# A change to a kernel

A Trainium2 kernel in Tile. Each change is traced through the code before it is run; then its result is given, and at the end why.

## The inputs

From the reference program:

~~~python
D_MODEL = 2048
BATCH = 1
SEQ = 256
DEPTH = 1
N_MEM = 256
EPS = 1e-6
NEG = -1e30
POOL_WINDOWS = (2, 4, 8, 16)
POOL_GROUPS = 4
POOL_GW = D_MODEL // 8
POOL_W = POOL_GROUPS * POOL_GW
SWA_CONFIGS = ((128, 1), (512, 4), (2048, 16))
SWA_GROUPS = 3
SWA_HPG = 4
SWA_HEADS = SWA_GROUPS * SWA_HPG
HEAD_DIM = 128
SWA_QKV = SWA_HEADS * HEAD_DIM
SWA_OUT = SWA_HPG * HEAD_DIM
BLK = 128
GLA_HEADS = 4
GLA_DK = D_MODEL // 16
GLA_DV = D_MODEL // 8
GLA_K = GLA_HEADS * GLA_DK
GLA_V = GLA_HEADS * GLA_DV
GLA_RANK = 16
GLA_TAU = 16.0
GLA_CHUNK = 64
MEM_HEADS = 4
MEM_W = MEM_HEADS * HEAD_DIM
N_BRANCH = 4
IN_SPLITS = (POOL_W, POOL_W,
             SWA_QKV, SWA_QKV, SWA_QKV, SWA_OUT,
             GLA_K, GLA_K, GLA_V, GLA_V, GLA_RANK,
             MEM_W, MEM_W,
             N_BRANCH * D_MODEL)
D_IN = sum(IN_SPLITS)
kernel_name = 'hybrid_pool_dilswa_gla_mem_block'
_drawn_inputs = setup_inputs
def setup_inputs(seed: int = 0) -> dict:
    key = jax.random.key(seed)
    ks = jax.random.split(key, 20)
    f32 = jnp.float32
    nrm = lambda k, shape, scale: (jax.random.normal(k, shape, f32) * scale)
    return {
        'x': nrm(ks[0], (BATCH, SEQ, D_MODEL), 1.0),
        'mem': nrm(ks[1], (BATCH, N_MEM, D_MODEL), 1.0),
        'g_pre': 1.0 + nrm(ks[2], (DEPTH, D_MODEL), 0.05),
        'g_post': 1.0 + nrm(ks[3], (DEPTH, D_MODEL), 0.05),
        'g_mem': 1.0 + nrm(ks[4], (DEPTH, D_MODEL), 0.05),
        'w_in': nrm(ks[5], (DEPTH, D_MODEL, D_IN), D_MODEL ** -0.5),
        'b_merge': nrm(ks[6], (DEPTH, N_BRANCH, D_MODEL), 0.1),
        'w_pool': nrm(ks[7], (DEPTH, POOL_GROUPS, POOL_GW, POOL_GW), POOL_GW ** -0.5),
        'pool_scale': 1.0 + nrm(ks[8], (DEPTH, POOL_W), 0.05),
        'w_alpha': nrm(ks[9], (DEPTH, GLA_RANK, GLA_K), GLA_RANK ** -0.5),
        'b_alpha': nrm(ks[10], (DEPTH, GLA_K), 0.1),
        'g_gla': 1.0 + nrm(ks[11], (DEPTH, GLA_V), 0.05),
        'w_mem_kv': nrm(ks[12], (DEPTH, D_MODEL, 2 * MEM_W), D_MODEL ** -0.5),
        'w_br_pool': nrm(ks[13], (DEPTH, POOL_W, D_MODEL), POOL_W ** -0.5),
        'w_br_swa': nrm(ks[14], (DEPTH, SWA_OUT, D_MODEL), SWA_OUT ** -0.5),
        'w_br_gla': nrm(ks[15], (DEPTH, GLA_V, D_MODEL), GLA_V ** -0.5),
        'w_br_mem': nrm(ks[16], (DEPTH, MEM_W, D_MODEL), MEM_W ** -0.5),
        'w_out': nrm(ks[17], (DEPTH, D_MODEL, D_MODEL), D_MODEL ** -0.5),
    }
def setup_inputs(seed=0):
    import zlib
    import numpy as np
    out = dict(_drawn_inputs(seed))
    spreads = {}
    factors = {}
    for name, (base, spread) in spreads.items():
        noise = np.random.default_rng([zlib.crc32(name.encode()), seed]).standard_normal(out[name].shape)
        drawn = base * np.exp(spread * noise) if base else spread * noise
        out[name] = __import__('jax').numpy.asarray(drawn.astype(out[name].dtype))
    for name, factor in factors.items():
        out[name] = (out[name] * factor).astype(out[name].dtype)
    return out
~~~

## The kernel

This version passes the check below. Parts that the changes do not touch are left out, as marked.

~~~python
from contextlib import ExitStack
import concourse.bass as bass
import concourse.tile as tile
from concourse import mybir
from concourse.masks import make_identity
from concourse._compat import with_exitstack
F32 = mybir.dt.float32
R = mybir.dt.float32r
AF = mybir.ActivationFunctionType
ALU = mybir.AluOpType
AX = mybir.AxisListType
P = 128
D = 2048
T = 256
KT = D // P
EPS = 1e-6
DH = 128
SCALE = DH ** -0.5
NEG = -1e30
POOL_WINDOWS = (2, 4, 8, 16)
SWA = ((128, 1), (512, 4), (2048, 16))
SLOPES = [2.0 ** (-8.0 * (h + 1) / 12) for h in range(12)]
CHUNK = 64
TAU = 16.0
CV_BLOCKS = ((0, 348), (348, 346), (694, 346))
NB_HILO = 5
NB_E8 = 13
NB_C4 = 9
NB_C2 = 7
GATE_SHARE = 1.4
@with_exitstack
def kernel_body(ctx, tc, ins, out):
    nc = tc.nc
    ten, vec, act, pool, sync = nc.tensor, nc.vector, nc.scalar, nc.gpsimd, nc.sync
    cst = ctx.enter_context(tc.tile_pool(name="cst", bufs=1))
    wp = ctx.enter_context(tc.tile_pool(name="wp", bufs=1))
    big = ctx.enter_context(tc.tile_pool(name="big", bufs=1))
    ps = ctx.enter_context(tc.tile_pool(name="ps", bufs=1, space=bass.MemoryType.PSUM))
    dram = ctx.enter_context(tc.tile_pool(name="dram", bufs=1, space=bass.MemoryType.DRAM))
    def e8(name, shape, dt=F32):
        return big.tile(shape, dt, tag="e8", bufs=NB_E8, name=name)
    def c4(name, shape, dt=F32):
        return big.tile(shape, dt, tag="c4", bufs=NB_C4, name=name)
    def c2(name, shape, dt=F32):
        return big.tile(shape, dt, tag="c2", bufs=NB_C2, name=name)
    def sm(name, shape):
        return ps.tile(shape, F32, tag="sm", bufs=2, name=name)
    def acc(name, shape):
        return ps.tile(shape, F32, tag="acc", bufs=2, name=name)
    def seven(name):
        return ps.tile([P, 512], F32, tag="seven", bufs=4, name=name)
    def spill(name, shape, dt):
        return dram.tile(shape, dt, name=name)
    def tiny(name, shape, bufs=4):
        return big.tile(shape, F32, tag="tiny", bufs=bufs, name=name)
    queue = []
    last_split = [None, None]
    pinned = [False]
    def behind():
        stack = ExitStack()
        for i in last_split:
            stack.enter_context(tc.issue_after(i))
        return stack
    def step(gen):
        if not pinned[0]:
            return next(gen, True)
        with behind():
            return next(gen, True)
    rate = [1]
    def pull(n):
        n *= rate[0]
        while n > 0 and queue:
            if step(queue[0][1]):
                queue.pop(0)
            else:
                n -= 1
    def drain(name):
        while any(q[0] == name for q in queue):
            try:
                next(queue[0][1])
            except StopIteration:
                queue.pop(0)
    gate_stream = [None]
    credit = [0.0]
    def gates(work):
        if gate_stream[0] is None:
            return
        credit[0] += GATE_SHARE * work
        while credit[0] > 0 and gate_stream[0] is not None:
            try:
                credit[0] -= next(gate_stream[0])
            except StopIteration:
                gate_stream[0] = None
    vecs = cst.tile([P, 52], F32, name="vecs")
    act.dma_start(vecs[:], ins["vecs"])
    ones = cst.tile([P, P], F32, name="ones")
    pool.memset(ones[:], 1.0)
    warm = cst.tile([P, 2], F32, name="warm")
    act.activation(warm[:], ones[:, 0:2], AF.Tanh)
    cold = sm("cold", [P, P])
    for _ in range(10):
        ten.matmul(cold[:], lhsT=ones[:], rhs=ones[:], start=True, stop=True)
    g_pre, g_mem = vecs[:, 0:16], vecs[:, 16:32]
    b_alpha, g_gla, p_scale = vecs[:, 32:36], vecs[:, 36:44], vecs[:, 44:52]
    ident = cst.tile([P, P], F32, name="ident")
    make_identity(nc, ident[:])
    half = cst.tile([P, 2], F32, name="half")
    pool.memset(half[:], -0.5)
    raw_count = [0]
    def new_raw():
        raw_count[0] += 1
        return e8(f"raw{raw_count[0]}", [P, 2048])
    def load_raw(src, n):
        raw = new_raw()
        sync.dma_start(raw[:, :n], src[:, :n])
        return raw
    def split_w(raw_ap, n, name):
        hi = wp.tile([P, 1024], R, tag="hi", bufs=NB_HILO, name=name + "h")
        lo = wp.tile([P, 1024], R, tag="lo", bufs=NB_HILO, name=name + "l")
        last_split[0] = act.activation(hi[:, :n], raw_ap, AF.Copy).ins
        last_split[1] = vec.tensor_tensor(lo[:, :n], raw_ap, hi[:, :n].bitcast(F32), op=ALU.subtract).ins
        return hi, lo
    def mm3(o, sh, sl, wh, wl, start=False, stop=False, again=False):
        ten.matmul(o, lhsT=sh, rhs=wh, start=start, stop=False, skip_group_check=again)
        ten.matmul(o, lhsT=sh, rhs=wl, start=False, stop=False, skip_group_check=again)
        ten.matmul(o, lhsT=sl, rhs=wh, start=False, stop=stop, skip_group_check=again)
    def a_block(name, units, stat, nw, evac, load=None, per_split=None, other=False, late=None):
        accs = [seven(f"{name}a{t}") if other else acc(f"{name}a{t}", [P, 512]) for t in range(2)]
        nk = 4 * len(units)
        for u, src in enumerate(units):
            raw = load_raw(src, 4 * nw) if load is None else load(u, src)
            nk_s = max(1, 1024 // nw) if per_split is None else per_split(u)
            for hf in range(4 // nk_s):
                hi, lo = split_w(raw[:, hf * nk_s * nw : (hf + 1) * nk_s * nw], nk_s * nw, f"{name}{u}{hf}")
                if late is not None:
                    with behind():
                        late()
                    late = None
                for t in range(2):
                    ts = slice(t * P, (t + 1) * P)
                    for kk in range(nk_s):
                        k = 4 * u + nk_s * hf + kk
                        ws = slice(kk * nw, (kk + 1) * nw)
                        sh, sl = stat(k)
                        mm3(accs[t][:, :nw], sh[:, ts], sl[:, ts], hi[:, ws], lo[:, ws], k == 0, k == nk - 1)
                if hf % 2 == 0:
                    pull(1)
                gates(nk_s * 6 * (nw / 2.4 + 14) * 1e-3)
            pull(1)
        def finish():
            for t in range(2):
                evac(t, accs[t][:, :nw])
        return finish
    def b_split(name, src):
        raw = load_raw(src, 2048)
        return [split_w(raw[:, hf * 1024 : (hf + 1) * 1024], 1024, f"{name}{hf}") for hf in range(2)]
    def b_unit(name, src, mov, evac, ready=None):
        a = acc(f"{name}a", [P, 512])
        if ready is None:
            raw = load_raw(src, 2048)
        for hf in range(2):
            hi, lo = ready[hf] if ready else split_w(raw[:, hf * 1024 : (hf + 1) * 1024], 1024, f"{name}{hf}")
            for kk in range(8):
                k = 8 * hf + kk
                ws = slice(kk * P, (kk + 1) * P)
                mh, _ = mov(k)
                ten.matmul(a[:], lhsT=hi[:, ws], rhs=mov.both(k), start=(k == 0), stop=False)
                ten.matmul(a[:, :T], lhsT=lo[:, ws], rhs=mh, start=False, stop=(k == KT - 1))
            if hf == 0:
                pull(1)
                gates(2.8)
        if pinned[0]:
            with behind():
                evac(name, a)
        else:
            evac(name, a)
        pull(1)
        gates(2.8)
    def two_sums(name, a, dst, scale=1.0):
        part = c2(f"{name}s", [P, T])
        act.activation(part[:], a[:, T:], AF.Copy, scale=scale)
        if scale == 1.0:
            vec.tensor_tensor(dst, a[:, :T], part[:], op=ALU.add)
        else:
            vec.scalar_tensor_tensor(dst, a[:, :T], scale, part[:], op0=ALU.mult, op1=ALU.add)
    def plain_evac(dst, scale=1.0):
        return lambda name, a: two_sums(name, a, dst, scale)
    def silu2_evac(dst):
        def evac(name, a):
            xg = c2(f"{name}x", [P, T])
            two_sums(name, a, xg[:])
            th = c2(f"{name}t", [P, T])
            act.activation(th[:], xg[:], AF.Tanh, scale=0.5)
            vec.scalar_tensor_tensor(dst, th[:], 1.0, xg[:], op0=ALU.add, op1=ALU.mult)
        return evac
    def put_hilo(hi, lo, full):
        act.activation(hi, full, AF.Copy)
        vec.tensor_tensor(lo, full, hi.bitcast(F32), op=ALU.subtract)
    def hilo_tiles(name):
        hl = [e8(f"{name}hl{i}", [P, 4, 2, T], R) for i in range(4)]
        def at(k):
            return hl[k // 4][:, k % 4, 0, :], hl[k // 4][:, k % 4, 1, :]
        at.both = lambda k: hl[k // 4][:, k % 4]
        at.four = lambda c, i: hl[c][:, :, i, :]
        return at
    def squares(total, dst, src, c):
        act.activation(dst, src, AF.Square)
        if c == 0:
            vec.tensor_tensor(total[:], dst[:, 0:2], dst[:, 2:4], op=ALU.add)
        else:
            vec.tensor_tensor(dst[:, 0:2], dst[:, 0:2], dst[:, 2:4], op=ALU.add)
            vec.tensor_tensor(total[:], total[:], dst[:, 0:2], op=ALU.add)
    def inv_rms_col(name, total, col):
        pc = sm(f"{name}pc", [P, 2, 2])
        for t in range(2):
            for i in range(2):
                ten.matmul(pc[:, t, :], lhsT=total[:, i, t * P : (t + 1) * P], rhs=ones[:, 0:2],
                           start=(i == 0), stop=(i == 1))
        vec.tensor_scalar(col, pc[:, :, 0], 1.0 / D, EPS, op0=ALU.mult, op1=ALU.add)
        pool.tensor_tensor(col, col, half[:], op=ALU.pow)
    def inv_rms_row(name, col):
        dg = c2(f"{name}dg", [P, T])
        for t in range(2):
            vec.tensor_scalar(dg[:, t * P : (t + 1) * P], ident[:], col[:, t : t + 1], None, op0=ALU.mult)
        yield
        pr = sm(f"{name}pr", [P, T])
        ten.matmul(pr[:], lhsT=ones[:], rhs=dg[:], start=True, stop=True)
        row = c2(f"{name}row", [P, T])
        vec.tensor_copy(row[:], pr[:])
        rows[name] = row
    rows = {}
    msq = c2("msq", [P, 2, T])
    mcol = cst.tile([P, 2], F32, name="mcol")
    kv = {}
    def m_norm():
        yield from inv_rms_row("m", mcol)
        yield
        km, vm = kv["k"], kv["v"]
        with behind():
            for t in range(2):
                act.activation(vm[:, t, :], vm[:, t, :], AF.Copy, scale=mcol[:, t : t + 1])
        yield
        for h in range(4):
            vec.tensor_tensor(km[:, h, :], km[:, h, :], rows["m"][:], op=ALU.mult)
        yield
    h_at = hilo_tiles("x")
    xsq = c2("xsq", [P, 2, T])
    xcol = cst.tile([P, 2], F32, name="xcol")
    xn = []
    def x_prep():
        yield
        for c in range(4):
            xn.append(c4(f"xn{c}", [P, 4, T]))
            sync.dma_start(xn[c][:], ins["xT"][:, 4 * c : 4 * c + 4, :])
            squares(xsq, c4(f"xs{c}", [P, 4, T])[:], xn[c][:], c)
            yield
        inv_rms_col("x", xsq, xcol[:])
        yield
        yield from inv_rms_row("x", xcol)
        yield
        for c in range(4):
# ... lines 262 to 270 left out
    def mem_chunk(c):
        hl = e8(f"mhl{c}", [P, 4, 2, T], R)
        rawx = c4(f"mr{c}", [P, 4, T])
        rv, rk = new_raw(), new_raw()
        wv = ins["w_vm"][0, c]
        wk = ins["w_km"][:, :, 512 * c : 512 * c + 512].rearrange("h p c -> p h c")
        if c == 0:
# ... lines 278 to 281 left out
            sync.dma_start(rv[:, 1024:2048], wv[:, 1024:2048])
        else:
            sync.dma_start(rawx[:], ins["memT"][:, 4 * c : 4 * c + 4, :])
            sync.dma_start(rv[:], wv)
        sync.dma_start(rk[:].rearrange("p (h c) -> p h c", h=4), wk)
        for i in range(4):
            g = g_mem[:, 4 * c + i : 4 * c + i + 1]
            act.activation(hl[:, i, 0, :], rawx[:, i, :], AF.Copy, scale=g)
            vec.scalar_tensor_tensor(hl[:, i, 1, :], rawx[:, i, :], g, hl[:, i, 0, :].bitcast(F32),
                                     op0=ALU.mult, op1=ALU.subtract)
        n = 512 if c == 0 else 1024
        for j in range(2048 // n):
            hi, lo = split_w(rv[:, j * n : (j + 1) * n], n, f"vm{c}{j}")
# ... lines 295 to 302 left out
        if c == 3:
            vm = kv["v"] = c4("vm", [P, 2, 512])
            for t in range(2):
                act.activation(vm[:, t, :], vm_acc[t][:], AF.Copy)
        squares(msq, rawx[:], rawx[:], c)
        for j in range(2):
            hi, lo = split_w(rk[:, 1024 * j : 1024 * j + 1024], 1024, f"km{c}{j}")
            if c == 3 and j == 1:
                ahead["cq0"] = b_split("cq0", ins["w_cqk"][0])
                pinned[0] = True
            for i in range(2):
                a = km_acc[2 * j + i]
                for k in range(4):
                    ws = slice(i * 512 + k * P, i * 512 + (k + 1) * P)
                    ten.matmul(a[:], lhsT=hi[:, ws], rhs=hl[:, k], start=(c == 0 and k == 0), stop=False)
                    ten.matmul(a[:, :T], lhsT=lo[:, ws], rhs=hl[:, k, 0, :], start=False, stop=(c == 3 and k == 3))
            pull(1)
    mem_chunk(0)
    queue.append(("xprep", x_prep()))
    for c in range(1, 4):
        mem_chunk(c)
    def km_evac():
        km = kv["k"] = c4("km", [P, 4, T])
        for h in range(4):
            two_sums(f"km{h}", km_acc[h], km[:, h, :])
            yield
        inv_rms_col("m", msq, mcol[:])
        yield
    drain("xprep")
    quarter = [e8(f"quarter{i}", [P, 2, 8, P], R) for i in range(4)]
    def quarter_prep():
        t0, t1 = slice(0, P), slice(P, T)
        for c in range(2):
            ks = slice(4 * c, 4 * c + 4)
            s = [c2(f"qs{c}{i}", [P, 4, P]) for i in range(4)]
            a11, a12, a21, a22 = xn[c][:, :, t0], xn[c + 2][:, :, t0], xn[c][:, :, t1], xn[c + 2][:, :, t1]
            for i, p, q in ((0, a21, a22), (1, a11, s[0][:]), (2, a21, a11), (3, a12, s[1][:])):
                vec.tensor_tensor(s[i][:], p, q, op=ALU.subtract)
                put_hilo(quarter[i][:, 0, ks, :], quarter[i][:, 1, ks, :], s[i][:])
                yield
    def quart(i, kk):
        return quarter[i][:, 0, kk, :], quarter[i][:, 1, kk, :]
    def tok(t, k):
        sh, sl = h_at(k)
        return sh[:, t * P : (t + 1) * P], sl[:, t * P : (t + 1) * P]
    brow = cst.tile([48, 512], R, name="brow")
    sel = cst.tile([48, 24], R, name="sel")
    walpha = cst.tile([16, 512], F32, name="walpha")
    big_cst = cst.tile([P, 1344], F32, name="big_cst")
    def bias_prep():
        pool.tensor_copy(walpha[:, 0:1], xcol[0:16, 0:1])
        pool.tensor_copy(big_cst[:, 0:1], xcol[:, 0:1])
        pool.dma_start(walpha[:], ins["w_alpha"])
        pool.dma_start(big_cst[:], ins["consts"])
        raw = c2("braw", [48, 512])
        pool.memset(raw[:], 0.0)
        rows = ins["b_merge"].rearrange("b (j c) -> (b j) c", c=512)
        pool.dma_start(raw[0:16, :], rows)
        pool.dma_start(raw[32:48, :], rows)
        act.activation(brow[:], raw[:], AF.Copy)
        vec.tensor_tensor(brow[32:48, :], raw[32:48, :], brow[32:48, :].bitcast(F32), op=ALU.subtract)
        one = c2("bsel", [48, 24])
        vec.tensor_tensor(one[:, 0:16], ident[0:48, 0:16], ident[0:48, 32:48], op=ALU.add)
        two = one[:, 0:16].rearrange("p (r i) -> p r i", i=2)
        vec.tensor_tensor(one[:, 16:24], two[:, :, 0], two[:, :, 1], op=ALU.add)
        vec.tensor_copy(sel[:], one[:])
        yield
    def bias(o, r):
        pick = c2(f"pick{r}", [48, P], R)
        vec.tensor_copy(pick[:], sel[:, r : r + 1].bitcast(F32).to_broadcast([48, P]))
        ten.matmul(o, lhsT=pick[:], rhs=brow[:], start=True, stop=False)
    gate_dram = {}
    def put_gate(b, j, t, src, dst):
        act.activation(dst, src, AF.Tanh, scale=0.5)
        gate_dram[b, j, t] = spill(f"gd{b}{j}{t}", [P, 512], F32)
        act.dma_start(gate_dram[b, j, t][:], dst)
    def gate_pair(b, jj):
        j0, j1 = 2 * jj, 2 * jj + 1
        def put(t, j, src, tmp):
            put_gate(b, j0 + j, t, src, tmp)
        return seven_products(f"{b}{jj}", ins["w_g"][b, j0 : j0 + 2], put, (4 * b + j0, 16 + 2 * b + jj))
    def value_pair():
        for g in range(3):
            sv.append(c4(f"sv{g}", [P, 2, 512]))
        def put(t, j, src, tmp):
            act.activation(sv[j][:, t, :], src, AF.Copy)
            values_done[0] = (t, j) == (0, 1)
        return seven_products("sv", ins["w_sv"][0:2], put, None)
    sv, values_done = [], [False]
    def seven_products(n, w, put, bias_rows):
        p1 = seven(f"p1{n}")
        if bias_rows:
            bias(p1[:], bias_rows[0])
        p1c = c2(f"p1c{n}", [P, 512])
        for u in range(4):
            raw = load_raw(w[0, u], 2048)
            for hf in range(2):
                hi, lo = split_w(raw[:, hf * 1024 : (hf + 1) * 1024], 1024, f"gu{n}{u}{hf}")
                for i in range(2):
                    k = 4 * u + 2 * hf + i
                    ws = slice(i * 512, (i + 1) * 512)
                    mm3(p1[:], *tok(0, k), hi[:, ws], lo[:, ws], k == 0 and not bias_rows, k % 8 == 7, k >= 8)
                if u == 1 and hf == 1:
                    act.activation(p1c[:], p1[:], AF.Copy)
                    yield 4.0
                else:
                    yield 0.35
        c11 = c2(f"c11{n}", [P, 512])
        put(0, 0, p1[:], c11[:])
        q4, q5, q6, q7 = [seven(f"q{i}{n}") for i in (4, 5, 6, 7)]
        if bias_rows:
            bias(q5[:], bias_rows[1])
        for kk in range(8):
            raw = new_raw()
            r4 = raw[:].rearrange("p (j u c) -> p j u c", j=2, u=2)
            u, cs = kk // 4, slice((kk % 4) * 512, (kk % 4 + 1) * 512)
            sync.dma_start(r4, w[:, u : u + 3 : 2, :, cs].rearrange("j u p c -> p j u c"))
            vec.tensor_tensor(r4[:, :, 0, :], r4[:, :, 0, :], r4[:, 1, :, :], op=ALU.add)
            vec.tensor_tensor(r4[:, 1, 1, :], r4[:, 1, 1, :], r4[:, 0, 0, :], op=ALU.add)
            hi, lo = split_w(raw[:, 1024:2048], 1024, f"gt{n}{kk}a")
            st, sp = kk == 0, kk == 7
            mm3(q7[:], *quart(2, kk), hi[:, 0:512], lo[:, 0:512], st, sp)
            mm3(q6[:], *quart(1, kk), hi[:, 512:1024], lo[:, 512:1024], st, sp)
            vec.tensor_tensor(r4[:, 0, 1, :], r4[:, 0, 1, :], r4[:, 1, 1, :], op=ALU.add)
            hi, lo = split_w(raw[:, 0:1024], 1024, f"gt{n}{kk}b")
            mm3(q5[:], *quart(0, kk), hi[:, 0:512], lo[:, 0:512], st and not bias_rows, sp)
            mm3(q4[:], *tok(1, kk + 8), hi[:, 512:1024], lo[:, 512:1024], st, sp)
            yield 6.6
        v3, c21 = c2(f"v3{n}", [P, 512]), c2(f"c21{n}", [P, 512])
        vec.tensor_tensor(p1c[:], q6[:], p1c[:], op=ALU.subtract)
        vec.tensor_tensor(v3[:], q7[:], p1c[:], op=ALU.add)
        vec.tensor_tensor(c21[:], q4[:], v3[:], op=ALU.subtract)
        put(1, 0, c21[:], c21[:])
        vec.tensor_tensor(v3[:], q5[:], v3[:], op=ALU.add)
        put(1, 1, v3[:], v3[:])
        vec.tensor_tensor(q5[:], q5[:], p1c[:], op=ALU.add)
        for u in range(2, 4):
            raw = load_raw(w[1, u], 2048)
            for hf in range(2):
                hi, lo = split_w(raw[:, hf * 1024 : (hf + 1) * 1024], 1024, f"gv{n}{u}{hf}")
                for i in range(2):
                    kk = 4 * (u - 2) + 2 * hf + i
                    ws = slice(i * 512, (i + 1) * 512)
                    mm3(q5[:], *quart(3, kk), hi[:, ws], lo[:, ws], False, kk == 7, True)
                yield 0.8
        c12 = c2(f"c12{n}", [P, 512])
        put(0, 1, q5[:], c12[:])
    def all_gates():
        for n in range(9):
            yield from value_pair() if n == 5 else gate_pair((n - (n > 5)) % 4, int(n - (n > 5) > 3))
    queue.append(("kmevac", km_evac()))
    queue.append(("quarters", bias_prep()))
    queue.append(("quarters", quarter_prep()))
    vec.tensor_scalar(g_gla, g_gla, 0.5, None, op0=ALU.mult)
    vec.tensor_scalar(p_scale, p_scale, 0.5, None, op0=ALU.mult)
    dist0 = big_cst[:, 0:384].rearrange("p (g j) -> p g j", g=3)
    dist1 = big_cst[:, 384:1152].rearrange("p (g j) -> p g j", g=3)
    amask = big_cst[:, 1152:1280]
    invc = big_cst[:, 1280:1344].rearrange("p (g j) -> p g j", g=4)
    gq = c4("gq", [P, 4, T])
    gk = c4("gk", [P, 4, T])
    cv = e8("cv", [P, 2, 1024])
    lr = cst.tile([P, 2, 16], F32, name="lr")
    cg_dram = {}
    yc_dram = [spill(f"ycd{i}", [P, 2, 4, T], R) for i in range(2)]
    def cv_evac(j):
        def evac(t, a):
            c0, n = CV_BLOCKS[j]
            nv = min(n, 1024 - c0)
            act.activation(cv[:, t, c0 : c0 + nv], a[:, :nv], AF.Copy)
            if nv < n:
                act.activation(lr[:, t, :], a[:, nv:n], AF.Copy)
        return evac
    def gla():
        scan_m = c4("scan_m", [P, 16, CHUNK])
        pool.memset(scan_m[:], 1.0)
        pool.memset(scan_m[:, :, 0:1], 0.0)
        aT = cst.tile([P, 2, 2, P], F32, name="aT")
        pool.memset(aT[:], 0.0)
        plr = sm("plr", [16, T])
        for t in range(2):
            ten.transpose(plr[:, t * P : (t + 1) * P], lr[:, t, :], ident[:])
        lrT = c2("lrT", [16, T])
        vec.tensor_copy(lrT[:], plr[:])
        yield
        z = c4("z", [P, 4, T])
        for hp in range(2):
            pz = sm(f"pz{hp}", [P, 2, T])
            for i in range(2):
                h = 2 * hp + i
                ten.matmul(pz[:, i, :], lhsT=walpha[:, h * P : (h + 1) * P], rhs=lrT[:], start=True, stop=True)
            for i in range(2):
                h = 2 * hp + i
                vec.tensor_scalar(z[:, h, :], pz[:, i, :], b_alpha[:, h : h + 1], None, op0=ALU.add)
        yield
        e = c4("e", [P, 4, T])
        act.activation(e[:], z[:], AF.Abs)
        act.activation(e[:], e[:], AF.Exp, scale=-1.0)
# ... lines 501 to 504 left out
        yield
        bc = c4("bc", [P, 16, CHUNK])
        vec.tensor_tensor_scan(bc[:].rearrange("p c i -> p (c i)"), scan_m[:].rearrange("p c i -> p (c i)"),
                               z[:].rearrange("p h t -> p (h t)"), 0.0, ALU.mult, ALU.add)
        yield
        bcf = bc[:].rearrange("p c i -> p (c i)")
        ep = c4("ep", [P, 4, T])
        epf = ep[:].rearrange("p h t -> p (h t)")
        act.activation(epf, bcf, AF.Exp, scale=1.0 / TAU)
        yield
        dec = cst.tile([P, 16], F32, name="dec")
        vec.tensor_copy(dec[:], ep[:].rearrange("p h (c i) -> p (h c) i", i=CHUNK)[:, :, CHUNK - 1])
        vec.tensor_tensor(gq[:], gq[:], ep[:], op=ALU.mult)
        yield
        kd = c4("kd", [P, 16, CHUNK])
        vec.tensor_tensor(kd[:], bc[:, :, CHUNK - 1 : CHUNK].to_broadcast([P, 16, CHUNK]), bc[:], op=ALU.subtract)
        yield
        act.activation(kd[:], kd[:], AF.Exp, scale=1.0 / TAU)
# ... lines 523 to 530 left out
        for h in range(4):
            hs = slice(h * 256, (h + 1) * 256)
            pa = sm(f"pa{h}", [P, 2, P])
            for t in range(2):
                ts = slice(t * P, (t + 1) * P)
                ten.matmul(pa[:, t, :], lhsT=gk[:, h, ts], rhs=gq[:, h, ts], start=True, stop=True)
            ah = aT[:, h % 2]
            for t in range(2):
                vec.copy_predicated(ah[:, t, :], amask.bitcast(mybir.dt.int32), pa[:, t, :])
            pk = sm(f"pk{h}", [P, 2, P])
            for t in range(2):
                ten.transpose(pk[:, t, :], kdh[:, h, t * P : (t + 1) * P], ident[:])
            kt = c2(f"kt{h}", [P, 2, P])
            act.activation(kt[:], pk[:], AF.Copy)
            yield
            pv0, pv1 = sm(f"pv{h}0", [P, 2, T]), sm(f"pv{h}1", [P, T])
            ten.matmul(pv0[:, 0, :], lhsT=kt[0:64, 0, :], rhs=cv[0:64, 0, hs], start=True, stop=True)
            ten.matmul(pv1[:], lhsT=kt[64:128, 0, :], rhs=cv[64:128, 0, hs], start=True, stop=True)
            ten.matmul(pv0[:, 1, :], lhsT=kt[0:64, 1, :], rhs=cv[0:64, 1, hs], start=True, stop=True)
            st = c4(f"state{h}", [P, 3, T])
            vec.tensor_copy(st[:, 0, :], pv0[:, 0, :])
            vec.scalar_tensor_tensor(st[:, 1, :], st[:, 0, :], dec[:, 4 * h + 1 : 4 * h + 2], pv1[:],
                                     op0=ALU.mult, op1=ALU.add)
            vec.scalar_tensor_tensor(st[:, 2, :], st[:, 1, :], dec[:, 4 * h + 2 : 4 * h + 3], pv0[:, 1, :],
                                     op0=ALU.mult, op1=ALU.add)
            yield
            yield
            po = sm(f"go{h}", [P, 2, T])
            for vt in range(2):
                vs = slice(h * 256 + vt * P, h * 256 + (vt + 1) * P)
                ss = slice(vt * P, (vt + 1) * P)
                ten.matmul(po[:, vt, 0:P], lhsT=cv[:, 0, vs], rhs=ah[:, 0, :], start=True, stop=False)
                ten.matmul(po[:, vt, 64:P], lhsT=st[:, 0, ss], rhs=gq[:, h, 64:P], start=False, stop=True)
                ten.matmul(po[:, vt, P:T], lhsT=cv[:, 1, vs], rhs=ah[:, 1, :], start=True, stop=False)
                ten.matmul(po[:, vt, P : P + 64], lhsT=st[:, 1, ss], rhs=gq[:, h, P : P + 64], start=False, stop=False)
                ten.matmul(po[:, vt, P + 64 : T], lhsT=st[:, 2, ss], rhs=gq[:, h, P + 64 : T], start=False, stop=True)
            o = c2(f"o{h}", [P, 2, T])
            act.activation(o[:], po[:], AF.Copy)
# ... lines 569 to 604 left out
    ones_r = cst.tile([P, P], R, name="ones_r")
    vec.tensor_copy(ones_r[:], ones[:])
    cqk = [(f"c{'qk'[n // 4]}{n % 4}", ins["w_cqk"][n]) for n in range(8)]
    for n in range(8):
        if n == 6:
            drain("quarters")
            pinned[0] = False
            gate_stream[0] = all_gates()
        if n < 6:
            ahead[cqk[n + 1][0]] = b_split(*cqk[n + 1])
        evac = plain_evac(gq[:, n, :], SCALE) if n < 4 else plain_evac(gk[:, n - 4, :])
        b_unit(*cqk[n], h_at, evac, ahead.pop(cqk[n][0], None))
    late = None
# ... lines 618 to 620 left out
    late()
    queue.append(("mnorm", m_norm()))
    queue.append(("gla", gla()))
    for h in range(4):
        cgate = c2(f"cgate{h}", [P, 2, T])
        for i in range(2):
            b_unit(f"cg{h}{i}", ins["w_cg"][2 * h + i], h_at, silu2_evac(cgate[:, i, :]))
        cg_dram[h] = spill(f"cgd{h}", [P, 2, T], F32)
        pool.dma_start(cg_dram[h][:], cgate[:])
    ym_dram = [spill("ymd", [P, 2, 4, T], R)]
    mq = c4("mq", [P, 4, T])
    mgate = c4("mgate", [P, 4, T])
    def mem_head(h):
        km, vm = kv["k"], kv["v"]
        p0 = sm(f"mp{h}", [P, 2, T])
        for it in range(2):
            ten.matmul(p0[:, it, :], lhsT=mq[:, h, it * P : (it + 1) * P], rhs=km[:, h, :],
                       start=True, stop=True)
        st = tiny(f"mst{h}", [P, 6])
        vec.tensor_reduce(st[:, 0:2], p0[:], axis=AX.X, op=ALU.max, negate=True)
        s = c2(f"ms{h}", [P, 2, T])
        for it in range(2):
# ... lines 643 to 650 left out
        for mt in range(2):
            for it in range(2):
                ten.transpose(pp[:, mt, it * P : (it + 1) * P], s[:, it, mt * P : (mt + 1) * P], ident[:])
        pT = c2(f"mpt{h}", [P, 2, T])
        act.activation(pT[:], pp[:], AF.Copy)
        yield
        po = sm(f"mo{h}", [P, T])
# ... lines 658 to 666 left out
    for h in range(4):
        b_unit(f"mq{h}", ins["w_mq"][h], h_at, plain_evac(mq[:, h, :], SCALE))
        b_unit(f"mg{h}", ins["w_mg"][h], h_at, silu2_evac(mgate[:, h, :]))
        queue.append(("mem", mem_head(h)))
    PAD = 16
    ya_dram = [spill(f"yad{i}", [P, 2, 4, T], R) for i in range(2)]
    agate = {}
    pooled = {}
    u_tiles = {}
    def pool_group(g):
        w = POOL_WINDOWS[g]
        u = u_tiles[g]
        cur, sh = u, 1
        while sh < w:
            nxt = c4(f"win{g}{sh}", [P, 2, PAD + T])
            if 2 * sh < w:
                pool.memset(nxt[:, :, 0:PAD], 0.0)
            vec.tensor_tensor(nxt[:, :, PAD:], cur[:, :, PAD:], cur[:, :, PAD - sh : PAD + T - sh], op=ALU.add)
            cur, sh = nxt, 2 * sh
            yield
        res = c2(f"pl{g}", [P, 2, T])
        vec.scalar_tensor_tensor(res[:], cur[:, :, PAD:], 1.0 / w, u[:, :, PAD:], op0=ALU.mult, op1=ALU.subtract)
        n = w - 1
        for ct in range(2):
            tmp = tiny(f"pt{g}{ct}", [P, 16])
            vec.tensor_tensor(tmp[:, :n], cur[:, ct, PAD : PAD + n], invc[:, g, :n], op=ALU.mult)
            vec.tensor_tensor(res[:, ct, :n], tmp[:, :n], u[:, ct, PAD : PAD + n], op=ALU.subtract)
        hl = c4(f"plh{g}", [P, 2, 2, T], R)
        put_hilo(hl[:, 0], hl[:, 1], res[:])
        pooled[g] = hl
        yield
    def mix(g):
        wr = c2(f"wpr{g}", [P, 512])
        pool.dma_start(wr[:], ins["w_pool"][g])
        yield from pool_group(g)
        hi, lo = split_w(wr[:], 512, f"wpl{g}")
        yield
        yield
        hl = pooled[g]
        a = sm(f"mx{g}", [P, 2, T])
        for dt_ in range(2):
            for ct in range(2):
                o = ct * 256 + dt_ * P
                b = a[:, dt_, :]
                ten.matmul(b, lhsT=hi[:, o : o + P], rhs=hl[:, 0, ct, :], start=(ct == 0), stop=False)
                ten.matmul(b, lhsT=hi[:, o : o + P], rhs=hl[:, 1, ct, :], start=False, stop=False)
                ten.matmul(b, lhsT=lo[:, o : o + P], rhs=hl[:, 0, ct, :], start=False, stop=(ct == 1))
        yield
        y = c2(f"ya{g}", [P, 2, T])
        for dt_ in range(2):
            f = 2 * g + dt_
            vec.scalar_tensor_tensor(y[:, dt_, :], a[:, dt_, :], p_scale[:, f : f + 1], agate[g][:, dt_, :],
                                     op0=ALU.mult, op1=ALU.mult)
        fs = slice(2 * (g % 2), 2 * (g % 2) + 2)
        yt = c4(f"yat{g}", [P, 2, 2, T], R)
        put_hilo(yt[:, 0], yt[:, 1], y[:])
        pool.dma_start(ya_dram[g // 2][:, :, fs, :], yt[:])
        yield
    drain("gla")
    rate[0] = 2
    for g in (3, 2, 1, 0):
        u = c4(f"u{g}", [P, 2, PAD + T])
        pool.memset(u[:, :, 0:PAD], 0.0)
        u_tiles[g] = u
        for ct in range(2):
            b_unit(f"av{g}{ct}", ins["w_av"][2 * g + ct], h_at, plain_evac(u[:, ct, PAD:]))
        agate[g] = c2(f"agate{g}", [P, 2, T])
        for ct in range(2):
            b_unit(f"ag{g}{ct}", ins["w_ag"][2 * g + ct], h_at, silu2_evac(agate[g][:, ct, :]))
        queue.append(("pool", mix(g)))
    while len(sv) < 3:
        gates(1.0)
    def sv_evac(j):
        def evac(t, a):
            act.activation(sv[j][:, t, :], a, AF.Copy)
        return evac
    a_block("sv2", [ins["w_sv"][2, u] for u in range(4)], h_at, 512, sv_evac(2))()
    yb_dram = [spill("ybd", [P, 2, 4, T], R)]
    rate[0] = 1
    sgate = c4("sgate", [P, 4, T])
    def swa_head(hh, q3, k3):
        while not values_done[0]:
            gates(1.0)
        pt = [None, None, None]
        for it in range(2):
            nj = P * (it + 1)
            s = c4(f"s{hh}{it}", [P, 3, nj])
            dist = dist1 if it else dist0
            if it == 0:
                p0 = sm(f"sp{hh}0", [P, 3, P])
                parts = [p0[:, g, :] for g in range(3)]
            else:
                p0, p1 = sm(f"sp{hh}1", [P, 2, T]), sm(f"sp{hh}2", [P, T])
                parts = [p0[:, 0, :], p0[:, 1, :], p1[:]]
            for g in range(3):
                ten.matmul(parts[g], lhsT=q3[:, g, it * P : (it + 1) * P], rhs=k3[:, g, :nj],
                           start=True, stop=True)
            for g in range(3):
                vec.scalar_tensor_tensor(s[:, g, :], dist[:, g, :], SLOPES[g * 4 + hh], parts[g],
                                         op0=ALU.mult, op1=ALU.add)
            yield
            st = tiny(f"st{hh}{it}", [P, 4])
            vec.tensor_reduce(st[:, 0:1], s[:], axis=AX.XY, op=ALU.max, negate=True)
            act.activation(s[:], s[:], AF.Exp, bias=st[:, 0:1], accum_out=st[:, 1:2])
            yield
            vec.reciprocal(st[:, 2:3], st[:, 1:2])
            vec.tensor_scalar(s[:], s[:], st[:, 2:3], None, op0=ALU.mult)
            yield
            if it == 0:
                s0 = s
        for g in range(3):
            pp = sm(f"tp{hh}{g}", [P, 3 * P])
            ten.transpose(pp[:, 0:P], s0[:, g, :], ident[:])
            ten.transpose(pp[:, P : 2 * P], s[:, g, 0:P], ident[:])
            ten.transpose(pp[:, 2 * P : 3 * P], s[:, g, P : 2 * P], ident[:])
            pt[g] = c2(f"pt{hh}{g}", [P, 3 * P])
            act.activation(pt[g][:], pp[:], AF.Copy)
            yield
        po = sm(f"po{hh}", [P, T])
        for g in range(3):
            vs = slice(hh * P, (hh + 1) * P)
            ten.matmul(po[:], lhsT=sv[g][:, 0, vs], rhs=pt[g][:, 0:T], start=(g == 0), stop=False)
            ten.matmul(po[:, P:T], lhsT=sv[g][:, 1, vs], rhs=pt[g][:, T : 3 * P], start=False, stop=(g == 2))
        y = c2(f"yb{hh}", [P, T])
        vec.scalar_tensor_tensor(y[:], po[:], 0.5, sgate[:, hh, :], op0=ALU.mult, op1=ALU.mult)
        yt = c2(f"ybt{hh}", [P, 2, T], R)
        put_hilo(yt[:, 0], yt[:, 1], y[:])
        pool.dma_start(yb_dram[0][:, :, hh, :], yt[:])
        yield
    for hh in range(4):
        q3 = c4(f"q3{hh}", [P, 3, T])
        k3 = c4(f"k3{hh}", [P, 3, T])
        for g in range(3):
            b_unit(f"sq{hh}{g}", ins["w_sqk"][hh * 6 + 2 * g], h_at, plain_evac(q3[:, g, :], SCALE))
            b_unit(f"sk{hh}{g}", ins["w_sqk"][hh * 6 + 2 * g + 1], h_at, plain_evac(k3[:, g, :]))
        b_unit(f"sg{hh}", ins["w_sg"][hh], h_at, silu2_evac(sgate[:, hh, :]))
        queue.append(("swa", swa_head(hh, q3, k3)))
    gates(1e9)
    mTh, mTl = [None] * 4, [None] * 4
    merged = [None] * 4
    def y_load(name, src):
        tiles = [e8(f"{name}{i}", [P, 2, 4, T], R) for i in range(len(src))]
        for i in range(len(src)):
            pool.dma_start(tiles[i][:], src[i][:])
        return lambda k: (tiles[k // 4][:, 0, k % 4, :], tiles[k // 4][:, 1, k % 4, :])
    for name in ("mnorm", "gla", "mem", "pool"):
        drain(name)
    at = {"mem": y_load("ym", ym_dram), "gla": y_load("yc", yc_dram), "pool": y_load("ya", ya_dram)}
    branches = (("mem", 3, 1), ("gla", 2, 2), ("pool", 0, 2), ("swa", 1, 1))
    def br_evac(i, b, j):
        gs = []
        for t in range(2):
            gs.append(c2(f"g{b}{j}{t}", [P, 512]))
            pool.dma_start(gs[t][:], gate_dram[b, j, t][:])
        def evac(t, a):
            m = merged[j][:, t, :]
            if i == 0:
                vec.scalar_tensor_tensor(m, gs[t][:], 1.0, a, op0=ALU.add, op1=ALU.mult)
            else:
                vec.scalar_tensor_tensor(gs[t][:], gs[t][:], 1.0, a, op0=ALU.add, op1=ALU.mult)
                vec.tensor_tensor(m, m, gs[t][:], op=ALU.add)
        return evac
    def transpose_block(j):
        mTh[j], mTl[j] = c4(f"mTh{j}", [P, 4, T], R), c4(f"mTl{j}", [P, 4, T], R)
        for kp in range(2):
            pp = sm(f"mtp{j}{kp}", [P, 2, T])
            for i in range(2):
                k = 2 * kp + i
                for t in range(2):
                    ten.transpose(pp[:, i, t * P : (t + 1) * P], merged[j][:, t, k * P : (k + 1) * P], ident[:])
            h, l = mTh[j][:, 2 * kp : 2 * kp + 2, :], mTl[j][:, 2 * kp : 2 * kp + 2, :]
            act.activation(h, pp[:], AF.Copy, scale=0.5)
            vec.scalar_tensor_tensor(l, pp[:], 0.5, h.bitcast(F32), op0=ALU.mult, op1=ALU.subtract)
    order = [(0, 0), (0, 1), (1, 0), (1, 1), (0, 2), (1, 2), (0, 3), (1, 3)]
    order += [(j, i) for j in (2, 3) for i in range(4)]
    for n, (j, i) in enumerate(order):
        name, b, nu = branches[i]
        if i == 0:
            merged[j] = c4(f"merged{j}", [P, 2, 512])
        if name not in at:
            drain("swa")
            at[name] = y_load("yb", yb_dram)
        a_block(f"b{name}{j}", [ins[f"w_br_{name}"][j, u] for u in range(nu)], at[name], 512, br_evac(i, b, j),
# ... lines 850 to 855 left out
    for dst in (gpost, xres[0], xres[1]):
        pool.tensor_copy(dst[:, 0:1], merged[2][:, 0, 511:512])
    sync.dma_start(gpost[:], ins["g_post"].to_broadcast([P, D]))
    for t in range(2):
        sync.dma_start(xres[t][:], ins["x"][t])
    ssq = cst.tile([P, 2, 5], F32, name="ossq")
    part = cst.tile([P, 2, 4], F32, name="opart")
    def o_evac(j, c0, n):
        js = slice(c0, c0 + n)
        def evac(t, a):
            junk = c2(f"oj{j}{t}", [P, n])
            act.activation(junk[:], a, AF.Square, accum_out=ssq[:, t, j : j + 1])
            vec.tensor_tensor(yg[t][:, js], a, gpost[:, js], op=ALU.mult)
        return evac
    def o_at(k):
        return mTh[k // 4][:, k % 4, :], mTl[k // 4][:, k % 4, :]
# ... lines 872 to 881 left out
        raw = load_raw(ins["w_last"][1, u], 1024)
# ... lines 883 to 902 left out
    def units_b(w):
        n = w.shape[1] // P
        return w.reshape(KT, P, n, P).transpose(2, 1, 0, 3).reshape(n, P, KT * P)
    def units_a(w, nw=512):
        k, n = w.shape
        w = w.reshape(k // 512, 4, P, n // nw, nw).transpose(3, 0, 2, 1, 4)
        return w.reshape(n // nw, k // 512, P, 4 * nw)
    def tok_t(a):
        return a.T.reshape(KT, P, T).transpose(1, 0, 2)
    def cols(v):
        return v.reshape(-1, P).T
# ... lines 914 to 958 left out
def kernel(**inputs):
# ... lines 960 to 966 left out
    for name, a in d.items():
        arrays[f"in_{name}"] = a
        ins[name] = nc.dram_tensor(f"in_{name}", a.shape, mybir.dt.from_np(a.dtype), kind="ExternalInput").ap()
    out = nc.dram_tensor("out_0", (T, D), F32, kind="ExternalOutput").ap()
# ... lines 971 to 975 left out
~~~

## The check

Each version is built for the chip and then run in the instruction-level simulator with its race detector on. The run must end, and the outputs must be finite and agree with the reference within bounds. A version can fail by a data race, a semaphore race, a deadlock, NaN or inf, wrong values, a read of memory that it has not written, or a refusal by the build. The simulator fills memory that was never written with NaN and refuses most reads of bytes that still belong to an earlier tile. Tile gives a tile its slot at its first write; tiles of one tag take their slots in the order in which the code first writes them, while other ready work may be reordered; a deadlock over slots is found when the kernel is built.

## Change 1, to the kernel above

~~~diff
--- before.py
+++ after.py
@@ -27,7 +27,7 @@
 NB_E8 = 13
 NB_C4 = 9
 NB_C2 = 7
-GATE_SHARE = 1.4
+GATE_SHARE = 1.38
 @with_exitstack
 def kernel_body(ctx, tc, ins, out):
     nc = tc.nc
@@ -345,8 +345,8 @@
     def tok(t, k):
         sh, sl = h_at(k)
         return sh[:, t * P : (t + 1) * P], sl[:, t * P : (t + 1) * P]
-    brow = cst.tile([48, 512], R, name="brow")
-    sel = cst.tile([48, 24], R, name="sel")
+    brow = cst.tile([P, 512], R, name="brow")
+    sel = cst.tile([P, 24], R, name="sel")
     walpha = cst.tile([16, 512], F32, name="walpha")
     big_cst = cst.tile([P, 1344], F32, name="big_cst")
     def bias_prep():
@@ -354,23 +354,21 @@
         pool.tensor_copy(big_cst[:, 0:1], xcol[:, 0:1])
         pool.dma_start(walpha[:], ins["w_alpha"])
         pool.dma_start(big_cst[:], ins["consts"])
-        raw = c2("braw", [48, 512])
+        raw = c2("braw", [P, 512])
         pool.memset(raw[:], 0.0)
         rows = ins["b_merge"].rearrange("b (j c) -> (b j) c", c=512)
         pool.dma_start(raw[0:16, :], rows)
         pool.dma_start(raw[32:48, :], rows)
         act.activation(brow[:], raw[:], AF.Copy)
         vec.tensor_tensor(brow[32:48, :], raw[32:48, :], brow[32:48, :].bitcast(F32), op=ALU.subtract)
-        one = c2("bsel", [48, 24])
-        vec.tensor_tensor(one[:, 0:16], ident[0:48, 0:16], ident[0:48, 32:48], op=ALU.add)
+        one = c2("bsel", [P, 24])
+        vec.tensor_tensor(one[:, 0:16], ident[:, 0:16], ident[:, 32:48], op=ALU.add)
         two = one[:, 0:16].rearrange("p (r i) -> p r i", i=2)
         vec.tensor_tensor(one[:, 16:24], two[:, :, 0], two[:, :, 1], op=ALU.add)
         vec.tensor_copy(sel[:], one[:])
         yield
     def bias(o, r):
-        pick = c2(f"pick{r}", [48, P], R)
-        vec.tensor_copy(pick[:], sel[:, r : r + 1].bitcast(F32).to_broadcast([48, P]))
-        ten.matmul(o, lhsT=pick[:], rhs=brow[:], start=True, stop=False)
+        ten.matmul(o, lhsT=sel[:, r : r + 1].to_broadcast([P, P]), rhs=brow[:], start=True, stop=False)
     gate_dram = {}
     def put_gate(b, j, t, src, dst):
         act.activation(dst, src, AF.Tanh, scale=0.5)
@@ -381,14 +379,14 @@
         def put(t, j, src, tmp):
             put_gate(b, j0 + j, t, src, tmp)
         return seven_products(f"{b}{jj}", ins["w_g"][b, j0 : j0 + 2], put, (4 * b + j0, 16 + 2 * b + jj))
+    sv_dram = {}
     def value_pair():
-        for g in range(3):
-            sv.append(c4(f"sv{g}", [P, 2, 512]))
         def put(t, j, src, tmp):
-            act.activation(sv[j][:, t, :], src, AF.Copy)
-            values_done[0] = (t, j) == (0, 1)
+            if src is not tmp:
+                act.activation(tmp, src, AF.Copy)
+            sv_dram[j, t] = spill(f"svd{j}{t}", [P, 512], F32)
+            act.dma_start(sv_dram[j, t][:], tmp)
         return seven_products("sv", ins["w_sv"][0:2], put, None)
-    sv, values_done = [], [False]
     def seven_products(n, w, put, bias_rows):
         p1 = seven(f"p1{n}")
         if bias_rows:
@@ -404,9 +402,7 @@
                     mm3(p1[:], *tok(0, k), hi[:, ws], lo[:, ws], k == 0 and not bias_rows, k % 8 == 7, k >= 8)
                 if u == 1 and hf == 1:
                     act.activation(p1c[:], p1[:], AF.Copy)
-                    yield 4.0
-                else:
-                    yield 0.35
+                yield 0.8
         c11 = c2(f"c11{n}", [P, 512])
         put(0, 0, p1[:], c11[:])
         q4, q5, q6, q7 = [seven(f"q{i}{n}") for i in (4, 5, 6, 7)]
@@ -432,9 +428,11 @@
         vec.tensor_tensor(p1c[:], q6[:], p1c[:], op=ALU.subtract)
         vec.tensor_tensor(v3[:], q7[:], p1c[:], op=ALU.add)
         vec.tensor_tensor(c21[:], q4[:], v3[:], op=ALU.subtract)
-        put(1, 0, c21[:], c21[:])
+        done = c21[:]
+        put(1, 0, done, done)
         vec.tensor_tensor(v3[:], q5[:], v3[:], op=ALU.add)
-        put(1, 1, v3[:], v3[:])
+        done = v3[:]
+        put(1, 1, done, done)
         vec.tensor_tensor(q5[:], q5[:], p1c[:], op=ALU.add)
         for u in range(2, 4):
             raw = load_raw(w[1, u], 2048)
@@ -449,7 +447,7 @@
         put(0, 1, q5[:], c12[:])
     def all_gates():
         for n in range(9):
-            yield from value_pair() if n == 5 else gate_pair((n - (n > 5)) % 4, int(n - (n > 5) > 3))
+            yield from value_pair() if n == 4 else gate_pair((n - (n > 4)) % 4, int(n > 4))
     queue.append(("kmevac", km_evac()))
     queue.append(("quarters", bias_prep()))
     queue.append(("quarters", quarter_prep()))
@@ -722,8 +720,6 @@
         put_hilo(yt[:, 0], yt[:, 1], y[:])
         pool.dma_start(ya_dram[g // 2][:, :, fs, :], yt[:])
         yield
-    drain("gla")
-    rate[0] = 2
     for g in (3, 2, 1, 0):
         u = c4(f"u{g}", [P, 2, PAD + T])
         pool.memset(u[:, :, 0:PAD], 0.0)
@@ -734,19 +730,21 @@
         for ct in range(2):
             b_unit(f"ag{g}{ct}", ins["w_ag"][2 * g + ct], h_at, silu2_evac(agate[g][:, ct, :]))
         queue.append(("pool", mix(g)))
-    while len(sv) < 3:
-        gates(1.0)
+    sv = [c4(f"sv{g}", [P, 2, 512]) for g in range(3)]
     def sv_evac(j):
         def evac(t, a):
             act.activation(sv[j][:, t, :], a, AF.Copy)
         return evac
+    rate[0] = 2
     a_block("sv2", [ins["w_sv"][2, u] for u in range(4)], h_at, 512, sv_evac(2))()
+    while len(sv_dram) < 4:
+        gates(1.0)
+    for j, t in sv_dram:
+        pool.dma_start(sv[j][:, t, :], sv_dram[j, t][:])
     yb_dram = [spill("ybd", [P, 2, 4, T], R)]
     rate[0] = 1
     sgate = c4("sgate", [P, 4, T])
     def swa_head(hh, q3, k3):
-        while not values_done[0]:
-            gates(1.0)
         pt = [None, None, None]
         for it in range(2):
             nj = P * (it + 1)
~~~

### Trace

1. The hunks in order.
 - `GATE_SHARE` becomes 1.38, which changes only Python pacing.
 - `brow`, `sel`, `raw` (tag c2) and `one` (c2) go from 48 to 128 partitions with the same columns.
 - `bias` drops the c2 tile `pick` and passes `sel[:, r : r + 1].to_broadcast([P, P])` as the stationary operand.
 - `value_pair` no longer fills `sv` in c4. It spills to `sv_dram`, through `c11`, `c21`, `v3`, `c12` in c2.
 - The yields in the first product loop become 0.8 each.
 - `put` receives one object `done` twice.
 - `all_gates` moves the value pair from n = 5 to n = 4.
 - `drain("gla")` and the early `rate[0] = 2` go away.
 - `sv` is created before the sv2 block, which runs at rate 2, and is then loaded by pool DMA.
 - `swa_head` loses its `values_done` loop.

2. Do the extra partitions hold defined data? `pool.memset(raw[:], 0.0)` covers all 128 rows, and the DMAs fill rows 0 to 15 and 32 to 47. `act.activation(brow[:], raw[:], AF.Copy)` writes every row. The subtraction turns rows 32 to 47 into the low part. `ident` is [128, 128], so `ident[:, 0:16]` and `ident[:, 32:48]` have equal start partitions. Rows 48 to 127 of both slices are zero. Row 0 of `one` has a 1 in column 0, and row 32 has a 1 there too. Column 16 adds columns 0 and 1. Rows 16 to 31 and 48 up contribute 0 times 0. The bias is unchanged.

3. Is the new stationary operand legal? It is SBUF float32r, one row step in dim 0, then step 0 with count 128. Dim 0 gives the partitions, and the later dim is an element step, which the Trainium skill's SBUF page describes as the encoding. K is 128 on both sides, the output is [128, 512] fp32, one bank. `sel` is written as R by `vec.tensor_copy(sel[:], one[:])`, so it is a rounded producer. The skill's step range for fast weight load includes 0 and in any case excludes fp32. No printed line refuses it, though the builder's own test is not visible. For r = 0 the column is ones in rows 0 and 32, giving high plus low of bias row 0; r = 23 is the last column of 24.

4. Does the identity test in `put` work? For (0, 0), `src` is `p1[:]` and `tmp` is `c11[:]`, distinct objects, so ACT copies PSUM to `c11` and the DMA reads SBUF. For (1, 0), `done = c21[:]` is passed twice, so `src is not tmp` is false and no copy is made; the DMA reads `c21`, written by the subtract. For (1, 1), `v3` was written by the add. For (0, 1), `q5[:]` is copied to `c12`. No DMA touches PSUM. For gates, `put_gate` applies Tanh as before. The four keys inserted as (j, t) are (0,0), (0,1), (1,1), (1,0).

5. Are all gates still produced? n = 0 to 3 gives pairs (0..3, 0). n = 4 is the value pair. n = 5 to 8 gives (4..7) % 4 = 0..3 with 1. All eight pairs exist, and `gates(1e9)` exhausts the stream before `br_evac` reads `gate_dram`.

6. Is `sv_dram` complete before it is read? `while len(sv_dram) < 4` runs the generator, and the last key is added in the same uninterrupted step as its `act.dma_start`. The stream still exists or has passed this point, so the loop ends. A pair costs 8*0.8 + 8*6.6 + 4*0.8 = 62.4, five pairs 312. Credit by then is about 34 b_units of 5.6 plus the cv blocks and sv2, times 1.38, near 350, so few extra trips are needed. The pool DMAs write all of `sv[0]` and `sv[1]`, and `finish()` writes both halves of `sv[2]`. All are emitted before the first `swa_head` is queued, so the removed `values_done` loop has nothing left to guard. Tile tracks the DRAM tile's write and read and places the wait.

7. Does c4 (9 slots) close on itself? First writes are now `sv[2]`, then `sv[0]`, `sv[1]`. In swa, `sv` (3), `sgate`, q3 and k3 of head hh, `s0`, and q3 and k3 of head hh+1 make 9. The tenth, s for it = 1, is written after the three matmuls that read the old q3 and k3 last, so those two slots return first. Earlier, the spill removes two long-lived c4 tiles from the gate stream.

8. Can the removed drain harm the order? The queue is first in, first out. From `mnorm` on, cg gives 8 * 2 = 16 pulls and mq/mg another 16 before the av loop, and `gla` takes most of them. Its left-out yields prevent an exact count. A remaining tail would hold `gq`, `gk`, a kd tile and a state; with `km`, `vm`, `mq`, `mgate` and `u3` that is 9, before `u2` is written. `drain("gla")` still stands before `y_load("yc", yc_dram)`, so `yc_dram` is written before its read.

9. Does c2 (7 slots) deadlock at rate 1? The av and ag loop gives 32 pulls; the mem heads take an unseen share, perhaps 24, so mixes start late. The tight point is the silu evac of ag0: `agate3..1` (3), `wpr3`, `p1c`, `xg`, `th` is 7, and `agate0` is the eighth. `wpr3` is freed by `split_w(wr[:], 512, ...)`, emitted a pull later. That split reads only `wr`, and the hi/lo slots that the b_units hold ahead of it are freed by matmuls into `acc` that do not need `agate0`. Ready work may be reordered, so the split can run and free the slot. `pl3` comes earlier in order than that split. `v3` and `c21` also drain by DMA. Dropping `pick` relieves this tag. The margin is thin, and the mem_head yields are left out.

10. Are there PSUM conflicts? The tags are unchanged: `p1` is released after `put(0, 0)`, and `seven` needs four for q4 to q7. Accumulation on `p1` still begins with the bias `start=True`, or k = 0 when there is none. `p1c` still snapshots after k = 7, with Tile ordering the ACT read against the next matmul.

11. Weighing. Values, indices and ordering close on printed lines. What stays open is the slot margin in c2 and c4 under the slower drain, and the builder's view of a step-0 stationary operand; neither shows a failure. The riskiest new access is the pool load of `sv[j][:, t, :]` from `sv_dram`, closed by `while len(sv_dram) < 4` and Tile's tracking. The forecast is a pass, with deadlock as the main alternative.

Verdict before the run: it passes the check (chance of passing: 70 in 100).

### Result

The version passed the check. It also gave the right result on a Trainium2 chip.

## Why change 1 passed

A near version deadlocked:

~~~text
DeadlockException: Deadlock detected!
Tile win22_5999 (needed by I-6000, InstMemset from kernel.py::679) is waiting for a slot of tag 'c4' of pool 'big' (bufs=9); all of that tag's slots are held by k30_5616, q30_5615, sv0_5326, sv1_5327, sv2_5328, u0_4817, u1_4473, u2_3966, win21_5918.
Tile sg0a_6278 (needed by I-6285, InstMatmult from kernel.py::165) is waiting for a slot of tag 'acc' of pool 'ps' (bufs=2); all of that tag's slots are held by sk02a_6194, sq02a_6083.
Tile p121_6705 (needed by I-6706, InstMatmult from kernel.py::369) is waiting for a slot of tag 'seven' of pool 'ps' (bufs=4); all of that tag's slots are held by q411_6028, q511_6029, q611_6030, q711_6031.
[cut]
~~~

From that version to this one:

~~~diff
--- before.py
+++ after.py
@@ -67,5 +67,7 @@
         with behind():
             return next(gen, True)
+    rate = [1]
     def pull(n):
+        n *= rate[0]
         while n > 0 and queue:
             if step(queue[0][1]):
@@ -734,4 +736,5 @@
             act.activation(sv[j][:, t, :], a, AF.Copy)
         return evac
+    rate[0] = 2
     a_block("sv2", [ins["w_sv"][2, u] for u in range(4)], h_at, 512, sv_evac(2))()
     while len(sv_dram) < 4:
@@ -740,4 +743,5 @@
         pool.dma_start(sv[j][:, t, :], sv_dram[j, t][:])
     yb_dram = [spill("ybd", [P, 2, 4, T], R)]
+    rate[0] = 1
     sgate = c4("sgate", [P, 4, T])
     def swa_head(hh, q3, k3):
~~~

The place that could most easily break is tag `c4` where the pool mixes meet the swa heads. Tile's deadlock message for the near version shows it: `win22` waits, and the nine slots are held by `u0`, `u1`, `u2`, `win21`, `sv0` to `sv2`, `q30` and `k30`. The last two are freed only by `swa_head`, which is queued behind the mix that needs `win22`. The rule, from the message and the code, is that a tile takes its slot at its first write, in code order.

The sv2 `a_block` makes 8 pulls: four units, two each. At the near version's rate they give 8 steps. With `rate[0] = 2` and `n *= rate[0]` they give 16. By the ids, `win22_5999` was made after `q30_5615` and before `sq02a_6083`, so within the first 8 swa pulls. Eight extra steps move it to the end of the sv2 loop or earlier, before `finish()` first writes `sv[2]` and before `q30` and `k30` are written.

The mix can then finish and return its window slots and `u2`. The `acc` and `seven` waits in the message are likely consequences. That the rest of the swa phase fits is shown by the passing run, not by a full count here.

The trace in hindsight. The forecast was right, but no step counted the deciding risk; step 11 only leaves the c4 margin open. Step 7 comes closest: "`sv` (3), `sgate`, q3 and k3 of head hh, `s0`, and q3 and k3 of head hh+1 make 9" adds up, yet omits the pending `u` and `win` tiles. Step 1 notes sv2 "runs at rate 2"; nothing uses it.

Step 9's tight point is a guess: the "is 7" counts `wpr3`, but `mix(3)` has 9 yields, so counting back from `win22` puts its first step after ag0's evac, likely leaving 6. Its "emitted a pull later" is false: five yields of `pool_group(3)` stand between the load of `wr` and its `split_w`. Steps 8 and 9 also rest on left-out yields.

The other recounted numbers hold: 62.4, 312, 16 and 32 pulls. The result settles the doubts on c2, c4 and the step-0 stationary operand.

To carry over. When a change moves `drain` or `rate[0]`, count the generator steps pulled before the next long-lived tiles of the same tag are first written, and include tiles still held by queued generators that must finish first.
